# A change to a kernel

A Trainium2 kernel in raw Bass. Each change is traced through the code before it is run; then its result is given, and at the end why.

## The inputs

From the reference program:

~~~python
D_MODEL = 1024
BATCH = 1
SEQ = 512
DEPTH = 2
N_META = 16
BLOCK = 128
EPS = 1e-6
FOX_HEADS = 8
FOX_HEAD_DIM = 64
MLA_HEADS = 8
MLA_Q_RANK = 256
MLA_KV_RANK = 128
MLA_NOPE_DIM = 64
MLA_ROPE_DIM = 32
MLA_V_DIM = 64
ROPE_THETA = 10000.0
SWA_Q_HEADS = 8
SWA_KV_HEADS = 2
SWA_HEAD_DIM = 64
WINDOW = 128
N_BRANCH = 3
BRANCH_WIDTH = FOX_HEADS * FOX_HEAD_DIM
D_FF = 2816
CONV_WIDTH = 3
IN_SPLITS = (FOX_HEADS * FOX_HEAD_DIM, FOX_HEADS * FOX_HEAD_DIM, FOX_HEADS * FOX_HEAD_DIM, FOX_HEADS,
             MLA_Q_RANK, MLA_KV_RANK, MLA_ROPE_DIM,
             SWA_Q_HEADS * SWA_HEAD_DIM, SWA_KV_HEADS * SWA_HEAD_DIM, SWA_KV_HEADS * SWA_HEAD_DIM,
             N_BRANCH * D_MODEL)
IN_WIDTH = sum(IN_SPLITS)
kernel_name = 'hybrid_fox_mla_swa_convffn'
_drawn_inputs = setup_inputs
def setup_inputs(seed: int = 0) -> dict:
    key = jax.random.key(seed)
    ks = jax.random.split(key, 23)
    f32 = jnp.float32
    nrm = lambda k, shape, s: jax.random.normal(k, shape, f32) * s
    gain = lambda k, shape: 1.0 + 0.1 * jax.random.normal(k, shape, f32)
    return {
        'x': nrm(ks[0], (BATCH, SEQ, D_MODEL), 1.0),
        'meta_tokens': nrm(ks[1], (N_META, D_MODEL), 1.0),
        'norm1_g': gain(ks[2], (DEPTH, D_MODEL)),
        'w_in': nrm(ks[3], (DEPTH, D_MODEL, IN_WIDTH), D_MODEL ** -0.5),
        'fox_forget_b': 3.0 + 0.1 * jax.random.normal(ks[4], (DEPTH, FOX_HEADS), f32),
        'fox_q_g': gain(ks[5], (DEPTH, FOX_HEAD_DIM)),
        'fox_k_g': gain(ks[6], (DEPTH, FOX_HEAD_DIM)),
        'mla_q_a_g': gain(ks[7], (DEPTH, MLA_Q_RANK)),
        'mla_w_q_up': nrm(ks[8], (DEPTH, MLA_Q_RANK, MLA_HEADS * (MLA_NOPE_DIM + MLA_ROPE_DIM)), MLA_Q_RANK ** -0.5),
        'mla_kv_a_g': gain(ks[9], (DEPTH, MLA_KV_RANK)),
        'mla_w_kv_up': nrm(ks[10], (DEPTH, MLA_KV_RANK, MLA_HEADS * (MLA_NOPE_DIM + MLA_V_DIM)), MLA_KV_RANK ** -0.5),
        'mla_q_g': gain(ks[11], (DEPTH, MLA_NOPE_DIM + MLA_ROPE_DIM)),
        'mla_k_g': gain(ks[12], (DEPTH, MLA_NOPE_DIM + MLA_ROPE_DIM)),
        'swa_q_g': gain(ks[13], (DEPTH, SWA_HEAD_DIM)),
        'swa_k_g': gain(ks[14], (DEPTH, SWA_HEAD_DIM)),
        'swa_sinks': nrm(ks[15], (DEPTH, SWA_Q_HEADS), 0.5),
        'w_branch': nrm(ks[16], (DEPTH, N_BRANCH, BRANCH_WIDTH, D_MODEL), BRANCH_WIDTH ** -0.5),
        'w_o': nrm(ks[17], (DEPTH, D_MODEL, D_MODEL), D_MODEL ** -0.5),
        'norm2_g': gain(ks[18], (DEPTH, D_MODEL)),
        'ffn_w_up': nrm(ks[19], (DEPTH, D_MODEL, 2 * D_FF), D_MODEL ** -0.5),
        'ffn_conv_w': nrm(ks[20], (DEPTH, CONV_WIDTH, 2 * D_FF), CONV_WIDTH ** -0.5),
        'ffn_conv_b': nrm(ks[21], (DEPTH, 2 * D_FF), 0.02),
        'ffn_w_down': nrm(ks[22], (DEPTH, D_FF, D_MODEL), D_FF ** -0.5),
    }
def setup_inputs(seed=0):
    import zlib
    import numpy as np
    out = dict(_drawn_inputs(seed))
    spreads = {}
    factors = {'fox_forget_b': 31.056,
     'mla_q_a_g': 4.684,
     'mla_kv_a_g': 2.97,
     'mla_q_g': 4.521,
     'mla_k_g': 4.714,
     'swa_q_g': 2.956,
     'swa_k_g': 2.999,
     'swa_sinks': 26.602,
     'ffn_conv_b': 2.684,
     'fox_k_g': 3.095}
    for name, (base, spread) in spreads.items():
        noise = np.random.default_rng([zlib.crc32(name.encode()), seed]).standard_normal(out[name].shape)
        drawn = base * np.exp(spread * noise) if base else spread * noise
        out[name] = jnp.asarray(drawn.astype(out[name].dtype))
    for name, factor in factors.items():
        out[name] = (out[name] * factor).astype(out[name].dtype)
    return out
~~~

## The kernel

This version passes the check below. Parts that the changes do not touch are left out, as marked.

~~~python
import concourse.bass as bass
import numpy as np
from concourse import mybir
F32 = mybir.dt.float32
F32R = mybir.dt.float32r
ALU = mybir.AluOpType
ACT = mybir.ActivationFunctionType
P = 128
D = 1024
DEPTH = 2
SEQ = 512
META = 16
# ... lines 13 to 28 left out
JOBS = [(FOX, p) for p in range(PAIRS)] + [(SWA, p) for p in range(PAIRS)] + [(MLA, p) for p in range(PAIRS)]
# ... lines 30 to 52 left out
CC_ID = 0
CC_ONE = CC_ID + P
CC_PAIR = CC_ONE + P
CC_GF = CC_PAIR + P
CC_ZERO = CC_GF + GAINS
CC_FIRST = CC_ZERO + 1
CC_CS = CC_FIRST
CC_WIDE = CC_CS + T
CC_SWM = CC_WIDE + WIDE
CC_BAND = CC_SWM + SWM
CC_TRI = CC_BAND + 1
# ... lines 64 to 69 stand in the diff
G_STORED_IN_H = {4: 0, 5: 1, 6: 4, 7: 5}
Y_LAST = [4, 5, 6, 7, 0, 1, 2, 3]
STAT_LAG = 2
NORM_LAG = 4
RS_LEAD = 17
BEGIN = [65, 94, 122, 161, 192, 222, 250, 282, 319, 354, 384, 429]
ORDER = 'fk0 gF0 fv0 fq1 fk1 gF1 fk2 fq2 fv1 fk3 fv2 fq3 gF2 sq0 sk gF3 fv3 gF4 sq1 sq2 sv gF6 gF5 yF0 gF7 cq0 cq1 yF1 sq3 yF2 yF3 ckv yF4 yF6 mq0 yF5 mv0 mq1 yF7 gS0 mk0 gS2 mv1 mq2 gS1 gS3 mq3 yS0 mk1 yS1 mq4 gS4 mv2 mq5 yS2 gS5 mk2 gS6 mq6 yS3 gS7 mq7 yS4 yS7 yS5 mk3 gM0 mv3 gM6 gM4 yS6 gM1 gM5 gM7 gM2 gM3'
# ... lines 77 to 82 left out
ZEROS = 10
ZERO_AT = 17
FIRST_STAT = 1
FIRST_LEAD = 16
# ... lines 87 to 93 stand in the diff
    c[:, CC_ID:CC_ID + P] = np.eye(P)
    c[:, CC_ONE:CC_ONE + P] = 1.0
    c[:HD, CC_PAIR:CC_PAIR + HD] = 1.0
    c[HD:, CC_PAIR + HD:CC_PAIR + P] = 1.0
# ... lines 98 to 133 left out
        self.sem = nc.alloc_semaphore(name)
# ... lines 135 to 137 left out
    def tick(self, key, by=1):
        self.n += by
        self.marks[key] = self.n
        return by
    def at(self, *key):
        return self.known[key] if self.known else 1
class Tile:
    def __init__(self, kind, m, i):
        self.kind, self.m, self.i = kind, m, i
        self.nk = BLOCKS[kind]
        self.slot = i % 2
        self.freed = None
        self.joint = None
        self.n = None
        self.raw = None
def mixer_plan():
    tiles, order, start, end = [], [], {}, {}
    def tile(kind, m=0):
        t = Tile(kind, m, len(tiles))
        tiles.append(t)
# ... lines 158 to 166 left out
        kind, m = name.rstrip("0123456789"), int("0" + name.lstrip("abcdefghijklmnopqrstuvwxyzFSM"))
# ... lines 168 to 175 left out
    for s in range(2):
        mine = [t for t in tiles if t.slot == s]
        for before, after in zip(mine, mine[1:]):
            next_in_slot[before.i] = start[after.i]
    end_of = {(t.kind, t.m): end[t.i] for t in tiles}
# ... lines 181 to 183 left out
    def place(step):
        return step + ({"bank": None, "before": []},)
    raws = 0
    for t in tiles:
        if t.kind in NORMED:
            t.raw = raws % 3
            raws += 2 if t.kind == "mq" else 1
    normed = 0
    for t in tiles:
        e = end[t.i]
        put(e, 0, "done", t)
        if t.kind in NORMED:
            t.n = normed
            normed += 1
            if t.kind == "cq":
                if t.m == 0:
                    continue
                t.joint = tiles[t.i - 1]
            late = LATE.get(t.kind, 0)
# ... lines 203 to 209 stand in the diff
            job = t.m + job if job is not None else 2 * PAIRS + t.m // 2 if t.kind == "mq" else None
            if job is not None and job >= 2:
                at = max(at, BEGIN[job - 2] + ST_END)
            put(at, 6, "newton", t)
            put(at + 1, 6, "norm", t, 0)
            if t.kind in ("cq", "mk"):
                put(at + 2, 6, "norm", t, 1)
            if t.kind == "mq":
# ... lines 218 to 220 left out
            if t.kind == "mk" and t.m == 0:
                put(e - RS_LEAD, 4, *place(("RS", 0)))
                put(e - RS_LEAD + 1, 4, *place(("RS", 1)))
        if t.kind in ("fv", "sv", "mv"):
            late = LATE.get(t.kind, 0)
# ... lines 226 to 230 left out
        if t.kind == "ff":
            put(e + FIRST_STAT, -1, "layer stat", True)
            put(e - 6, -1, "layer stat", False)
            for step, at, rank in zip(("decay", "decay2", "extras", "extras2", "rope", "rope2"), START, (1, 7, 8, 4, 8, 8)):
                put(e + at, rank, step, 0)
            for n in range(ZEROS):
                put(ZERO_FIRST[n], 8, "zero", 0, n)
                put(ZERO_FIRST[-1] + 2 + 2 * n, 8, "zero", 1, n)
                put(ZERO_AT + ZERO_STEP * n, 8, "first zero", n)
# ... lines 240 to 246 left out
    for j, (br, p) in enumerate(JOBS):
        b = BEGIN[j]
        if br == MLA:
            if p < 2:
                put(b - M_LEAD - 9, 4, "ones", j)
# ... lines 252 to 279 left out
    plan = {"tiles": tiles, "order": order}
    for engine in ("pe", "dve", "act", "pool", "sp"):
# ... lines 282 to 284 left out
    turn, holder = 0, [None, None, None]
    for s in plan["pe"]:
        kind = s[0]
# ... lines 288 to 312 left out
        holder[turn] = takes
# ... lines 314 to 318 left out
        if t.kind in ("g", "y"):
# ... lines 320 to 334 left out
def build(nc, W, H, PRM, CST, POS, OUT, SCR, counts):
    plan = mixer_plan()
    tiles, order = plan["tiles"], plan["order"]
    LB = len(PLAN)
    at = [(nc.sbuf_base + 63) // 64 * 64]
# ... lines 340 to 381 left out
    at[0] = act_at
# ... lines 383 to 385 left out
    at[0] = mixer_end
    rawt = sb("rawt", [P, 3, T])
    sq_at = at[0]
    sq = sb("sq", [P, 2, T])
# ... lines 390 to 401 left out
    hsq = sq
# ... lines 403 to 406 left out
    cst = sb("cst", [P, CC_ALL])
    exact = sb("exact", [P, 2, P], F32R, offset=cst_at + 4 * CC_ONE)
# ... lines 409 to 416 left out
    unit = sb("unit", [P, 2])
    assert at[0] <= nc.sbuf_usable_end, (at[0], nc.sbuf_usable_end)
    ps = [nc.alloc_psum_tensor(f"ps{i}", [P, 1024], F32) for i in range(4)]
    banks = [ps[2][:, 0:512], ps[2][:, 512:1024], ps[3][:, 0:512]]
# ... lines 421 to 426 stand in the diff
    sq_lo = sqr[:, 1, :]
    cs = cst[:, CC_CS:CC_CS + T]
    CENTRE = 512 - TH
    SLOTS = (2, 3, 0, 1)
    DN_SLOTS = (2, 3, 0, 1, 0, 1, 2, 3)
    def full(slot):
        return ps[slot][:, CENTRE:CENTRE + T]
    def last_bank(m):
        return ps[SLOTS[m // 2]][:, m % 2 * 512:m % 2 * 512 + SEQ]
    def half(slot, j):
        return ps[slot][:, CENTRE + j * TH:CENTRE + (j + 1) * TH]
    signals = []
    def S(name):
        s = Signal(nc, name, counts)
        signals.append(s)
        return s
    s_first = nc.alloc_semaphore("first_constants_loaded")
# ... lines 444 to 453 left out
    residual_updated = S("residual_updated")
    residual_squared = S("residual_squared")
    sum_ready = S("sum_squares_ready")
    high_ready = S("high_part_ready")
    low_ready = S("low_part_ready")
# ... lines 459 to 466 stand in the diff
    layer_scale = S("layer_scale_ready")
    values_scaled = S("values_scaled")
    raw_taken = S("tile_scaled_down")
    query_turned = S("query_turned")
# ... lines 471 to 529 left out
    act_high = S("gated_high_part")
    act_low = S("gated_low_part")
    dve_step = S("dve_step")
    act_step = S("act_step")
    pool_step = S("pool_step")
# ... lines 535 to 540 stand in the diff
        if t.kind in NORMED:
            if t.kind == "cq" and t.m == 0:
                return copied, (t.i,)
            return (stat_copied if t.kind == "mq" else stat_taken), (t.i,)
        if t.kind in ("fv", "sv"):
# ... lines 546 to 552 left out
    for a, b in zip(tiles, tiles[2:]):
        previous[b.i] = a
    value_sets = ["fv0", "fv1", "fv2", "fv3", "sv0", "sv1", "mv0", "mv1", "mv2", "mv3"]
    def value_set(br, p):
        return value_sets.index({FOX: f"fv{p}", SWA: f"sv{p // 2}", MLA: f"mv{p}"}[br])
# ... lines 558 to 561 left out
    last_y = {t.m[0]: t.i for t in tiles if t.kind == "y"}
    stat_before, low_before, raw_before = {}, {}, {}
    prior, held, raws = None, {}, {}
    for t in tiles:
        if t.kind not in NORMED:
            continue
        places = [t.raw, (t.raw + 1) % 3] if t.kind == "mq" else [t.raw]
        raw_before[t.i] = [raws[i] for i in places if i in raws]
        for i in places:
            raws[i] = t.i
        if t.kind == "cq" and t.m == 0:
# ... lines 573 to 575 left out
        slots = (0, 1) if t.kind in ("cq", "mk") else (0,) if t.kind == "ckv" else (t.n % 2,)
# ... lines 577 to 602 left out
    def max_ranges(br, part):
        b = int(part[0])
        q = slice(META + (b - 1) * P, META + b * P)
        if part == "4a":
            return q, [(1, TH, 0)], cst[:, CC_WIDE:CC_WIDE + TH]
# ... lines 608 to 630 left out
    with block as blk:
        @blk.sync
        def _(sp):
# ... lines 634 to 647 left out
            sp.dma_start(cst[:, 0:CC_FIRST], CST[:, 0:CC_FIRST]).then_inc(s_first, 16)
            sp.dma_start(cst[:, CC_FIRST:CC_ALL], CST[:, CC_FIRST:CC_ALL]).then_inc(s_cst, 16)
# ... lines 650 to 652 left out
            for l in range(DEPTH):
# ... lines 654 to 677 left out
                last = len(JOBS) - 1
                sp.wait_ge(scores_ready.sem, scores_ready.at(l, last, 1, 4))
# ... lines 680 to 696 left out
        def _(pool):
            began = {"last": None}
            def settled():
                if began["last"]:
                    sem, n = began["last"]
# ... lines 702 to 717 left out
            def fill(t, lo, hi, i, e, c0, c1, value, by=1):
# ... lines 719 to 722 left out
                began["last"] = (pool_step.sem, pool_step.n)
# ... lines 724 to 733 left out
            began["last"] = (pool_step.sem, pool_step.n)
# ... lines 735 to 740 left out
            for l in range(DEPTH):
                n_blocks = 0
                for s in plan["pool"]:
# ... lines 744 to 762 left out
                    elif s[0] == "zero values":
# ... lines 764 to 768 left out
                        began["last"] = (pool_step.sem, pool_step.n)
# ... lines 770 to 772 left out
                        began["last"] = (pool_step.sem, pool_step.n)
# ... lines 774 to 792 left out
                    elif s[0] == "extras2":
# ... lines 794 to 800 left out
                        for e in range(2):
# ... lines 802 to 805 left out
                            began["last"] = (pool_step.sem, pool_step.n)
                            if br == SWA and p < 2:
# ... lines 808 to 810 left out
                                began["last"] = (pool_step.sem, pool_step.n)
# ... lines 812 to 819 left out
                    elif s[0] == "high":
                        t = s[1]
                        if t.kind in ("fq", "sq"):
                            j = FIRST_JOB[SWA if t.kind == "sq" else FOX] + t.m
                            i = j % 2
                            for e in range(2):
# ... lines 826 to 828 left out
                                nc.gpsimd.tensor_tensor(yq[own, i, e, :], q32[own, t.n % 2, :],
                                                        xq[own, i, e, :].bitcast(F32), ALU.subtract).then_inc(
                                    query_low.sem, query_low.tick((l, j, e)))
                                began["last"] = (query_low.sem, query_low.n)
                        elif t.kind == "fk":
                            j = t.m
                            i = j % 2
                            for e in range(2):
# ... lines 837 to 839 left out
                                nc.gpsimd.tensor_tensor(yk[other, i, e, 1:T + 1], q32[own, t.n % 2, :],
                                                        xk[own, i, e, 1:T + 1].bitcast(F32), ALU.subtract).then_inc(
                                    key_low.sem, key_low.tick((l, j, e)))
                                began["last"] = (key_low.sem, key_low.n)
                        elif t.kind == "sk":
                            pool.wait_ge(key_high.sem, key_high.at(l, "sk"))
                            settled()
                            nc.gpsimd.tensor_tensor(skl[:, :], q32[:, t.n % 2, :], skh[:, :].bitcast(F32),
                                                    ALU.subtract).then_inc(key_low.sem, key_low.tick((l, "sk")))
                            began["last"] = (key_low.sem, key_low.n)
                        elif t.kind == "cq":
                            for k in range(2):
                                pool.wait_ge(latent_high.sem, latent_high.at(l, "lat", k))
                                settled()
                                nc.gpsimd.tensor_tensor(latl[:, k, :], q32[:, k, :], lath[:, k, :].bitcast(F32),
                                                        ALU.subtract).then_inc(
                                    latent_ready.sem, latent_ready.tick((l, k)))
                                began["last"] = (latent_ready.sem, latent_ready.n)
                        elif t.kind == "ckv":
                            pool.wait_ge(latent_high.sem, latent_high.at(l, "lat", 2))
                            settled()
                            nc.gpsimd.tensor_tensor(latl[:, 2, :], q32[:, 0, :], lath[:, 2, :].bitcast(F32),
                                                    ALU.subtract).then_inc(
                                latent_ready.sem, latent_ready.tick((l, 2)))
                            began["last"] = (latent_ready.sem, latent_ready.n)
                        elif t.kind == "mq":
# ... lines 866 to 868 left out
                            nc.gpsimd.tensor_tensor(yq[0:MQ, j % 2, e, :], q32[0:MQ, t.n % 2, :],
                                                    xq[0:MQ, j % 2, e, :].bitcast(F32), ALU.subtract).then_inc(
                                query_low.sem, query_low.tick((l, j, e)))
                            began["last"] = (query_low.sem, query_low.n)
                        elif t.kind == "mk":
                            j = FIRST_JOB[MLA] + t.m
                            for e in range(2):
                                pool.wait_ge(key_high.sem, key_high.at(l, j, e))
                                settled()
                                nc.gpsimd.tensor_tensor(yk[0:MQ, j % 2, e, 1:T + 1], q32[0:MQ, e, :],
                                                        xk[0:MQ, j % 2, e, 1:T + 1].bitcast(F32),
                                                        ALU.subtract).then_inc(
                                    key_low.sem, key_low.tick((l, j, e)))
                                began["last"] = (key_low.sem, key_low.n)
                    elif s[0] == "head copy":
# ... lines 884 to 886 left out
                        nc.gpsimd.tensor_tensor(otl[:, ot_at(j), :], oraw[:, :], oth[:, ot_at(j), :].bitcast(F32),
                                                ALU.subtract).then_inc(heads_low.sem, heads_low.tick((l, j)))
                        began["last"] = (heads_low.sem, heads_low.n)
# ... lines 890 to 892 left out
        def _(act):
# ... lines 894 to 903 left out
            def guess_root(n, bias):
                follows(nc.scalar.activation(square[:, :], ssum[:, :], ACT.Ln, scale=1.0 / n, bias=bias))
                follows(nc.scalar.activation(rstd[:, :], square[:, :], ACT.Exp, scale=-0.5))
                return nc.scalar.activation(square[:, :], rstd[:, :], ACT.Square)
            def rsqrt_guess(key, slot, n):
                act.wait_ge(stat_ready.sem, stat_ready.at(*key))
                copy(ssum[:, :], full(slot)).then_inc(stat_copied.sem, stat_copied.tick(key))
# ... lines 911 to 919 left out
            for k in range(KD):
# ... lines 921 to 923 left out
                nc.scalar.activation(merged[:, k, :], h[:, k, :], ACT.Square).then_inc(
                    residual_squared.sem, residual_squared.tick((-1, "dn", k)))
            for l in range(DEPTH):
                for s in plan["act"]:
                    if s[0] == "layer stat":
                        if s[1] != (l == 0):
                            continue
                        logarithms()
                        act.wait_ge(ready_made.sem, ready_made.at())
                        rsqrt_guess((l, "n1"), 2, D).then_inc(guess_ready.sem, guess_ready.tick((l, "n1")))
                    elif s[0] == "done":
# ... lines 935 to 954 stand in the diff
                                act.wait_ge(heads_low.sem, heads_low.at(l - 1, len(JOBS) - 1))
                            copy(oraw[0:HEADS, :], full(t.slot)[0:HEADS, :]).then_inc(
                                logit_taken.sem, logit_taken.tick((l,)))
                            copy(krt[HD:P, :], full(t.slot)[HD:P, :]).then_inc(
                                rope_copied.sem, rope_copied.tick((l,)))
                        elif t.kind == "mv":
# ... lines 961 to 964 left out
                            copy(vt[:, 1:T + 1], full(t.slot)).then_inc(
                                values_copied.sem, values_copied.tick((l, t.kind, t.m)))
                    elif s[0] == "stat":
# ... lines 968 to 970 left out
                        if stat_before[t.i] is not None:
# ... lines 972 to 974 left out
                        if t.kind == "mq":
                            ins = rsqrt_guess((l, t.i), t.slot, n)
                        else:
                            act.wait_ge(stat_taken.sem, stat_taken.at(l, t.i))
                            ins = guess_root(n, epsb[:, 0:1] if t.kind == "mk" else 0.0)
# ... lines 980 to 1006 left out
                    elif s[0] == "high":
                        t = s[1]
                        here = q32[:, t.n % 2, :]
                        j = {"fq": 0, "fk": 0, "sq": PAIRS, "mk": 2 * PAIRS}.get(t.kind, -1)
                        j = FIRST_JOB[MLA] + t.m // 2 if t.kind == "mq" else t.m + j if j >= 0 else None
                        if j is not None:
# ... lines 1013 to 1018 left out
                        if t.kind in ("fq", "sq", "fk"):
# ... lines 1020 to 1032 left out
                        elif t.kind == "sk":
                            act.wait_ge(raw_taken.sem, raw_taken.at(l, t.i))
                            copy(skh[:, :], here).then_inc(key_high.sem, key_high.tick((l, "sk")))
                        elif t.kind == "cq":
                            for k in range(2):
                                act.wait_ge(raw_taken.sem, raw_taken.at(l, t.joint.i if k == 0 else t.i))
# ... lines 1039 to 1054 left out
                    elif s[0] == "kfill":
# ... lines 1056 to 1059 left out
                        act.wait_ge(key_low.sem, key_low.at(l, "sk"))
# ... lines 1061 to 1071 left out
                    elif s[0] == "rope":
                        act.wait_ge(rope_scaled.sem, rope_scaled.at(l))
                        nc.scalar.activation(krr[ROPE:HD, :], krt[HD:MQ, :], ACT.Square).then_inc(
# ... lines 1075 to 1081 left out
                    elif s[0] in ("VT", "VE"):
                        t, second, place = s[1], s[2], s[3]
                        n = value_sets.index(f"{t.kind}{t.m}") + second
                        last = s[0] == "VE"
# ... lines 1086 to 1134 left out
                    elif s[0] == "ST":
# ... lines 1136 to 1140 left out
                        before = pt_before(j, e, t)
                        if before is not None:
                            act.wait_ge(product_done.sem, product_done.at(l, *before))
# ... lines 1144 to 1171 left out
                def square_residual(which, k):
# ... lines 1173 to 1175 left out
                    nc.scalar.activation(hsq[:, k % 2, :], h[:, k, :], ACT.Square).then_inc(
# ... lines 1177 to 1211 left out
        def _(pe):
# ... lines 1213 to 1218 left out
            def gemm(n, slot, x_hi, x_lo, first, last, skip=0):
                a_hi, a_lo = weights(n)
                parts = [(half(slot, 0)[:, skip:TH], slice(skip, TH)), (half(slot, 1), slice(TH, T))]
                for j, (out, sl) in enumerate(parts):
                    a = nc.tensor.matmul(out, a_hi, x_hi[:, sl], start=first, stop=False)
# ... lines 1224 to 1226 left out
                for out, sl in parts:
                    ins = nc.tensor.matmul(out, a_lo, x_hi[:, sl], start=False, stop=last)
                return ins
            def gemm_in_bank(n, out, x_hi, x_lo, first, last):
                a_hi, a_lo = weights(n)
                a = nc.tensor.matmul(out, a_hi, x_hi, start=first, stop=False)
# ... lines 1233 to 1235 left out
                return nc.tensor.matmul(out, a_lo, x_hi, start=False, stop=last)
            def stat(slot, rhs, lhs, first=True, last=True):
                for j in range(2):
                    ins = nc.tensor.matmul(half(slot, j), lhs, rhs[:, j * TH:(j + 1) * TH], start=first, stop=last)
                return ins
            def bank_free(l, place):
                for name, key in place["before"]:
                    pe.wait_ge(by_name[name].sem, by_name[name].at(l, *key))
            for l in range(DEPTH):
# ... lines 1245 to 1248 left out
                for s in plan["pe"]:
                    if s[0] == "block":
# ... lines 1251 to 1258 left out
                        if t.kind == "mq":
                            pe.wait_ge(latent_ready.sem, latent_ready.at(l, k))
                            x_hi, x_lo = lath[:, k, :], latl[:, k, :]
                        elif t.kind in ("mk", "mv"):
                            pe.wait_ge(latent_ready.sem, latent_ready.at(l, 2))
                            x_hi, x_lo = lath[:, 2, :], latl[:, 2, :]
                        elif t.kind == "y":
                            j = FIRST_JOB[t.m[0]] + k
                            if j not in seen:
                                pe.wait_ge(heads_low.sem, heads_low.at(l, j))
                                seen.add(j)
# ... lines 1270 to 1272 left out
                        ins = gemm(l * LB + n_blocks, t.slot, x_hi, x_lo, k == 0, k == t.nk - 1,
                                   two_before if t.kind in ("g", "y") else 0)
                        n_blocks += 1
                        if k == t.nk - 1:
                            ins.then_inc(tile_ready.sem, tile_ready.tick((l, t.i)))
                    elif s[0] == "layer stat":
                        if s[1] != (l == 0):
# ... lines 1280 to 1296 stand in the diff
                            stat_ready.marks[(l, "sq", t.n - 1)] = stat_ready.n
                    elif s[0] == "RS":
                        j, place = s[1], s[2]
                        pe.wait_ge(rope_squared.sem, rope_squared.at(l))
                        bank_free(l, place)
                        nc.tensor.matmul(banks[place["bank"]][:, 0:TH], ones[ROPE:HD, :],
# ... lines 1303 to 1323 left out
                    elif s[0] in ("M", "MM"):
# ... lines 1325 to 1330 left out
                        if s[0] == "MM":
                            for e in range(2):
                                rows = rows_of(br, e)[0]
                                ins = nc.tensor.matmul(bank[0:META, 32 * e:32 * e + META], xq[rows, i, e, 0:META],
                                                       xk[rows, i, e, 1:1 + META], start=True, stop=True)
                            ins.then_inc(scores_made.sem, scores_made.tick((l, j, 1, "0")))
                        else:
                            e, part = s[2], s[3]
                            rows = rows_of(br, e)[0]
# ... lines 1340 to 1352 left out
                            for k0, nk, col in ranges:
                                ins = nc.tensor.matmul(bank[:, col:col + nk], xq[rows, i, e, q],
                                                       xk[rows, i, e, k0:k0 + nk], start=True, stop=True)
# ... lines 1356 to 1365 left out
                    elif s[0] in ("STM", "ST"):
# ... lines 1367 to 1382 left out
                        for e in range(2) if s[0] == "STM" else (s[2],):
# ... lines 1384 to 1390 left out
                            rows = rows_of(br, e)[1]
# ... lines 1392 to 1454 left out
                for m in range(2, KD):
                    slot = SLOTS[m % 4]
# ... lines 1457 to 1465 left out
                for t in range(2 * FT):
                    slot = SLOTS[t % 4]
# ... lines 1468 to 1480 left out
                    if t == 0:
                        pe.wait_ge(sum_ready.sem, sum_ready.at(l, "wo", KD - 1))
                        pe.wait_ge(residual_updated.sem, residual_updated.at(l, "wo", KD - 1))
                        stat(1, hsum[:, :], ones).then_inc(stat_ready.sem, stat_ready.tick((l, "n2")))
                for m in range(KD):
                    slot = DN_SLOTS[m]
# ... lines 1487 to 1500 left out
                    else:
                        before = max(i for i in range(m) if DN_SLOTS[i] == slot)
                        pe.wait_ge(residual_updated.sem, residual_updated.at(l, "dn", before))
# ... lines 1504 to 1511 left out
        def _(dve):
# ... lines 1513 to 1526 left out
            def newton(l, name, n, has_eps=False, out=rstd):
# ... lines 1528 to 1530 left out
                else:
                    ins = nc.vector.scalar_tensor_tensor(out=square[:, :], in0=ssum[:, :], scalar=n * EPS,
                                                         in1=square[:, :], op0=ALU.add, op1=ALU.mult)
                step(ins, l, "newton", name)
                nc.vector.scalar_tensor_tensor(out=out[:, :], in0=square[:, :], scalar=-3.0 * n, in1=rstd[:, :],
                                               op0=ALU.add, op1=ALU.mult).then_inc(
                    normed.sem, normed.tick((l, name)))
                dve.wait_ge(normed.sem, normed.at(l, name))
            def low_input(l, k):
                dve.wait_ge(high_ready.sem, high_ready.at(l, "n1", k))
                nc.vector.scalar_tensor_tensor(out=xl[:, k, :], in0=h[:, k, :], scalar=prm[:, l, PC_N1 + k:PC_N1 + k + 1],
                                               in1=xh[:, k, :].bitcast(F32), op0=ALU.mult, op1=ALU.subtract).then_inc(
                    low_ready.sem, low_ready.tick((l, "n1", k)))
            def low_of_merged(l, d):
                dve.wait_ge(merged_high.sem, merged_high.at(l, d))
                nc.vector.tensor_tensor(ml[:, d, :], merged[:, d, :], mh[:, d, :].bitcast(F32),
                                        ALU.subtract).then_inc(merged_low.sem, merged_low.tick((l, d)))
            def sum_square(l, which, k):
# ... lines 1549 to 1553 left out
                else:
                    dve.wait_ge(sum_ready.sem, sum_ready.at(l, which, k - 1))
                    nc.vector.tensor_tensor(hsum[:, :], hsum[:, :], squares, ALU.add).then_inc(
                        sum_ready.sem, sum_ready.tick((l, which, k)))
            def low_parts_taken(l, t):
                for b, i in low_before[t.i]:
                    if b.kind in ("fq", "sq"):
                        j = FIRST_JOB[SWA if b.kind == "sq" else FOX] + b.m
# ... lines 1562 to 1566 left out
                    elif b.kind == "sk":
                        dve.wait_ge(key_low.sem, key_low.at(l, "sk"))
                    elif b.kind in ("cq", "ckv"):
                        dve.wait_ge(latent_ready.sem, latent_ready.at(l, 2 if b.kind == "ckv" else i))
                    elif b.kind == "mq":
                        dve.wait_ge(query_low.sem, query_low.at(l, FIRST_JOB[MLA] + b.m // 2, b.m % 2))
                    else:
                        dve.wait_ge(key_low.sem, key_low.at(l, FIRST_JOB[MLA] + b.m, i))
            nc.vector.memset(epsb[:, :], EPS)
# ... lines 1576 to 1584 stand in the diff
                if k == 0:
                    high_part(0)
                    dve.wait_ge(s_hi, 1)
                    nc.vector.tensor_tensor(wl[0][:, :], raw[:, 0, :], wh[0][:, :].bitcast(F32), ALU.subtract).then_inc(
                        s_lo, 1)
# ... lines 1590 to 1595 left out
            for k in range(KD - 4, KD):
                sum_square(-1, "dn", k)
            dve.wait_ge(s_first, 16)
            for l in range(DEPTH):
                nc.vector.tensor_tensor(gain[:, l, :], prm[:, l, 0:GAINS], cst[:, CC_GF:CC_GF + GAINS], ALU.mult)
# ... lines 1601 to 1606 stand in the diff
                    if s[0] == "block":
                        advance(l, n_blocks)
                        n_blocks += 1
                    elif s[0] == "layer stat":
                        if s[1] != (l == 0):
                            continue
                        newton(l, "n1", D, out=lrstd)
                        nc.vector.tensor_scalar(teps[:, :], ssum[:, :], EPS / D, EPS * EPS, ALU.mult, ALU.add).then_inc(
                            layer_scale.sem, layer_scale.tick((l,)))
                        dve.wait_ge(layer_scale.sem, layer_scale.at(l))
# ... lines 1617 to 1631 stand in the diff
                        dve.wait_ge(squared.sem, squared.at(l, t.i))
                        nc.vector.tensor_tensor(sq_lo[rows, :], sq[rows, 1, :], sq_hi[rows, :].bitcast(F32),
                                                ALU.subtract).then_inc(
                            squares_split.sem, squares_split.tick((l, t.i)))
                    elif s[0] == "stat":
                        t = s[1]
                        if t.kind == "mk":
                            dve.wait_ge(stat_ready.sem, stat_ready.at(l, t.i))
                            dve.wait_ge(rope_summed.sem, rope_summed.at(l, 1))
                            dve.wait_ge(raw_taken.sem, raw_taken.at(l, stat_before[t.i]))
                            nc.vector.tensor_tensor(ssum[:, :], full(t.slot), rope_sum, ALU.add).then_inc(
                                stat_taken.sem, stat_taken.tick((l, t.i)))
                        elif t.kind != "mq":
                            dve.wait_ge(stat_ready.sem, stat_ready.at(l, t.i))
                            if stat_before[t.i] is not None:
                                dve.wait_ge(raw_taken.sem, raw_taken.at(l, stat_before[t.i]))
                            nc.vector.scalar_tensor_tensor(
                                out=ssum[:, :], in0=teps[:, :], scalar=float(MEAN_OF[t.kind]), in1=full(t.slot),
                                op0=ALU.mult, op1=ALU.add).then_inc(stat_taken.sem, stat_taken.tick((l, t.i)))
                    elif s[0] == "done":
                        t = s[1]
                        src = full(t.slot)
                        if t.kind in ("fv", "sv"):
# ... lines 1655 to 1662 left out
                        elif t.kind == "g":
# ... lines 1664 to 1666 left out
                            elif t.m[0] != FOX:
                                before = gate_before(t.m)
                                if before is None:
                                    dve.wait_ge(key_filled.sem, key_filled.at(l, FIRST_JOB[SWA] + 3))
                                else:
                                    dve.wait_ge(gate_used.sem, gate_used.at(l, "sum", *before))
# ... lines 1673 to 1675 left out
                        elif t.kind == "mq":
                            dve.wait_ge(tile_ready.sem, tile_ready.at(l, t.i))
                            main, turned = rawt[:, t.raw, :], rawt[:, (t.raw + 1) % 3, :]
                            for before in raw_before[t.i]:
                                dve.wait_ge(raw_taken.sem, raw_taken.at(l, before))
                            nc.vector.tensor_tensor(turned[HD:MQ, :], src[MQ:P, :], gq[MQ:P, :], ALU.mult)
                            dve.wait_ge(squared.sem, squared.at(l, t.i))
                            nc.vector.tensor_tensor(main[0:MQ, :], src[0:MQ, :], gq[0:MQ, :], ALU.mult).then_inc(
                                query_turned.sem, query_turned.tick((l, t.i)))
                        elif t.kind == "y":
# ... lines 1686 to 1689 left out
                            nc.vector.scalar_tensor_tensor(out=gate, in0=gate, scalar=1.0, in1=src, op0=ALU.add,
# ... lines 1691 to 1693 left out
                            if br != FOX:
                                nc.vector.tensor_tensor(merged[:, d, :], merged[:, d, :], gate, ALU.add).then_inc(
# ... lines 1696 to 1708 left out
                    elif s[0] == "decay2":
# ... lines 1710 to 1718 left out
                        nc.vector.tensor_tensor(nd[0:HEADS, 1, :], nld, nd[0:HEADS, 0, :].bitcast(F32),
                                                ALU.subtract).then_inc(decay_ready.sem, decay_ready.tick((l,)))
                    elif s[0] == "turn":
# ... lines 1722 to 1724 left out
                        nc.vector.tensor_tensor(main[HD:MQ, :], main[HD:MQ, :], turned[HD:MQ, :], ALU.add).then_inc(
# ... lines 1726 to 1762 left out
                    elif s[0] == "rope":
                        gk, first = gsb[:, 2, :], gsb[:, 3, :]
# ... lines 1765 to 1771 left out
                    elif s[0] == "rope2":
                        gk, first = gsb[:, 2, :], gsb[:, 3, :]
# ... lines 1774 to 1779 left out
                    elif s[0] in ("M", "MM"):
# ... lines 1781 to 1795 left out
                        else:
# ... lines 1797 to 1812 left out
                            nc.vector.tensor_tensor_reduce(sc, sc, mask, -1.0, start, ALU.add, ALU.min, dst).then_inc(
                                max_taken.sem, max_taken.tick((l, j, e, part)))
                    elif s[0] == "STM":
# ... lines 1816 to 1822 left out
                        nc.vector.tensor_tensor(sc, sc, mask, ALU.add).then_inc(
                            meta_masked.sem, meta_masked.tick((l, j)))
                    elif s[0] == "ST":
# ... lines 1826 to 1835 left out
                        nc.vector.tensor_tensor(sc, sc, cst[0:nk, a:a + n], ALU.add).then_inc(
# ... lines 1837 to 1851 left out
                def residual(which, k, slot, scalar):
                    dve.wait_ge(tile_ready.sem, tile_ready.at(l, which, k))
                    nc.vector.scalar_tensor_tensor(out=h[:, k, :], in0=full(slot), scalar=scalar, in1=h[:, k, :],
                                                   op0=ALU.mult, op1=ALU.add).then_inc(
# ... lines 1856 to 1861 left out
                for m in range(KD):
# ... lines 1863 to 1867 left out
                    nc.vector.scalar_tensor_tensor(out=xl[:, m, :], in0=h[:, m, :],
                                                   scalar=gain[:, l, PC_N2 + m:PC_N2 + m + 1],
                                                   in1=xh[:, m, :].bitcast(F32), op0=ALU.mult, op1=ALU.subtract).then_inc(
# ... lines 1871 to 1873 left out
                for f in range(FT):
                    for side, dst in ((0, cg), (1, cv)):
# ... lines 1876 to 1890 left out
                        nc.vector.scalar_tensor_tensor(
                            out=dst[:, skip + 2:T], in0=src[:, skip:T - 2], scalar=prm[:, l, cw:cw + 1],
                            in1=dst[:, skip + 2:T], op0=ALU.mult, op1=ALU.add).then_inc(
# ... lines 1894 to 1900 left out
                    nc.vector.tensor_tensor(al[:, f, skip:T], cv[:, f % 2, skip:T], ah[:, f, skip:T].bitcast(F32),
                                            ALU.subtract).then_inc(act_low.sem, act_low.tick((l, f)))
                for m in range(KD):
                    advance_by(FT)
                    if l + 1 == DEPTH:
                        dve.wait_ge(tile_ready.sem, tile_ready.at(l, "dn", m))
                        nc.vector.tensor_tensor(h[:, m, META:T], last_bank(m), h[:, m, META:T], ALU.add).then_inc(
# ... lines 1908 to 1920 left out
        at = {"fq": O_FQ, "fk": O_FK, "fv": O_FV, "cq": O_CQ, "ckv": O_CKV, "sq": O_SQ, "sk": O_SK, "sv": O_SV}
# ... lines 1922 to 2011 left out
~~~

## The check

Each version is built for the chip and then run in the instruction-level simulator with its race detector on. The run must end, and the outputs must be finite and agree with the reference within bounds. A version can fail by a data race, a semaphore race, a deadlock, NaN or inf, wrong values, a read of memory that it has not written, or a refusal by the build. The simulator fills memory that was never written with NaN and refuses most reads of bytes that still belong to an earlier tile.

## Change 1, to the kernel above

~~~diff
--- before.py
+++ after.py
@@ -64,6 +64,7 @@
 CC_T0 = CC_BAND + 2 * P
 CC_ALL = CC_T0 + SEQ
 MEAN_OF = {"fq": HD, "fk": HD, "sq": HD, "sk": HD, "cq": 2 * P, "ckv": P, "mq": MQ, "mk": MQ}
+SPLIT_SQUARES = ('mk', 'sq')
 NORMED = ("fq", "fk", "sq", "sk", "cq", "ckv", "mq", "mk")
 BLOCKS = {"ff": KD, "fq": KD, "fk": KD, "fv": KD, "cq": KD, "ckv": KD, "sq": KD, "sk": KD, "sv": KD,
           "mq": 2, "mk": 1, "mv": 1, "g": KD, "y": PAIRS}
@@ -87,7 +88,7 @@
 FIRST_STEP = 0.8
 START = [12, 16, 4, 18, 21, 26, 11]
 LAG = {('dve', 'layer stat'): 1, ('dve', 'M'): 1, ('dve', 'MM'): 1, ('act', 'O'): -1, ('pool', 'high'): 2, ('act', 'head copy'): 1, ('act', 'tanh'): -1, ('dve', 'rope2'): 1, ('dve', 'decay'): 1, ('dve', 'rope'): 2, ('act', 'inverse'): 4, ('dve', 'heads'): 2, ('act', 'VT'): -1, ('dve', 'join'): 1, ('dve', 'VT'): 1, ('pe', 'MM'): 1, ('dve', 'turn'): 1}
-LATE = {'sk': 2, 'cq': 2, 'fv': 1}
+LATE = {'sk': 2, 'cq': 2, 'fv': 1, 'sq': 1}
 def constants():
     c = np.zeros((P, CC_ALL), np.float32)
     i = np.arange(P)[:, None]
@@ -203,7 +204,7 @@
             put(min(e + STAT_LAG + late, next_in_slot[t.i] - 1), 3, "stat", t)
             if t.joint:
                 put(e + 1, 3, "join", t)
-            else:
+            if t.kind in SPLIT_SQUARES:
                 put(e + 1, 3, "split", t)
             at = e + NORM_LAG + late
             job = {"fq": 0, "fk": 0, "sq": PAIRS, "mk": 2 * PAIRS}.get(t.kind)
@@ -421,6 +422,7 @@
     heads_out = ps[3][:, 512:1024]
     ident = cst[:, CC_ID:CC_ID + P]
     ones = exact[:, 0, :].bitcast(F32)
+    pair = exact[:, 1, :].bitcast(F32)
     ones_r = exact[:, 0, :]
     pair_r = exact[:, 1, :]
     sq_hi = sqr[:, 0, :]
@@ -459,8 +461,8 @@
     copied = S("tile_copied")
     squared = S("tile_squared")
     squares_joined = S("latent_squares_joined")
-    squares_rounded = S("latent_squares_rounded")
     squares_split = S("squares_split")
+    ones_rounded = S("ones_rounded")
     stat_ready = S("statistic_ready")
     guess_ready = S("rsqrt_guess_ready")
     stat_copied = S("statistic_copied")
@@ -535,6 +537,13 @@
     by_name = {"stat_copied": stat_copied, "values_ended": values_ended, "max_taken": max_taken, "shift_placed": shift_placed, "values_placed": values_placed,
                "meta_probs_ready": meta_probs_ready, "probs_ready": probs_ready,
                "meta_heads_copied": meta_heads_copied, "rope_summed": rope_summed}
+    square_before, holder = {}, [None, None]
+    for t in tiles:
+        if t.kind in NORMED:
+            places = (0, 1) if t.kind in SPLIT_SQUARES else (t.n % 2,)
+            square_before[t.i] = sorted({holder[p] for p in places if holder[p] is not None})
+            for p in places:
+                holder[p] = t.n
     def frees(t):
         if t.kind == "ff":
             return rope_copied, ()
@@ -935,20 +944,18 @@
                         t = s[1]
                         if t.kind in NORMED:
                             act.wait_ge(tile_ready.sem, tile_ready.at(l, t.i))
-                            if t.n >= 1 and not t.joint:
-                                act.wait_ge(stat_ready.sem, stat_ready.at(l, "sq", t.n - 1))
+                            for before in square_before[t.i]:
+                                act.wait_ge(stat_ready.sem, stat_ready.at(l, "sq", before))
                             rows = slice(0, MQ) if t.kind == "mq" else slice(0, P)
+                            if t.kind in SPLIT_SQUARES:
+                                nc.scalar.activation(sq_hi[rows, :], full(t.slot)[rows, :], ACT.Square)
+                            place = 1 if t.kind in SPLIT_SQUARES else t.n % 2
+                            nc.scalar.activation(sq[rows, place, :], full(t.slot)[rows, :],
+                                                 ACT.Square).then_inc(squared.sem, squared.tick((l, t.i)))
                             if t.kind != "mq":
                                 for before in raw_before[t.i]:
                                     act.wait_ge(raw_taken.sem, raw_taken.at(l, before))
                                 copy(rawt[:, t.raw, :], full(t.slot)).then_inc(copied.sem, copied.tick((l, t.i)))
-                            if t.kind == "cq":
-                                nc.scalar.activation(sq[:, 1 - t.m, :], full(t.slot),
-                                                     ACT.Square).then_inc(squared.sem, squared.tick((l, t.i)))
-                            else:
-                                nc.scalar.activation(sq_hi[rows, :], full(t.slot)[rows, :], ACT.Square)
-                                nc.scalar.activation(sq[rows, 1, :], full(t.slot)[rows, :],
-                                                     ACT.Square).then_inc(squared.sem, squared.tick((l, t.i)))
                         elif t.kind == "ff":
                             act.wait_ge(tile_ready.sem, tile_ready.at(l, t.i))
                             if l > 0:
@@ -1280,17 +1287,28 @@
                             continue
                         if l == 0:
                             pe.wait_ge(s_first, 16)
+                            pe.wait_ge(ones_rounded.sem, ones_rounded.at(0))
                         pe.wait_ge(sum_ready.sem, sum_ready.at(l - 1, "dn", KD - 1))
                         stat(2, hsum[:, :], ones).then_inc(stat_ready.sem, stat_ready.tick((l, "n1")))
                     elif s[0] == "stat":
                         t = s[1]
-                        pe.wait_ge(squares_split.sem, squares_split.at(l, t.i))
                         rows = slice(0, MQ) if t.kind == "mq" else slice(0, P)
+                        single = t.kind in ("cq", "mq", "ckv")
+                        if t.kind in SPLIT_SQUARES:
+                            pe.wait_ge(squares_split.sem, squares_split.at(l, t.i))
+                        else:
+                            pe.wait_ge(squared.sem, squared.at(l, t.i))
+                        if t.kind == "cq":
+                            pe.wait_ge(squares_joined.sem, squares_joined.at(l))
                         if t.kind == "mq":
                             pe.wait_ge(query_turned.sem, query_turned.at(l, t.i))
-                        lhs = ones_r if t.kind in ("cq", "mq", "ckv") else pair_r
-                        stat(t.slot, sq_hi[rows, :], lhs[rows, :], last=False)
-                        ins = stat(t.slot, sq_lo[rows, :], lhs[rows, :], first=False)
+                        if t.kind in SPLIT_SQUARES:
+                            lhs = ones_r if single else pair_r
+                            stat(t.slot, sq_hi[rows, :], lhs[rows, :], last=False)
+                            ins = stat(t.slot, sq_lo[rows, :], lhs[rows, :], first=False)
+                        else:
+                            lhs = ones if single else pair
+                            ins = stat(t.slot, sq[rows, t.n % 2, :], lhs[rows, :])
                         ins.then_inc(stat_ready.sem, stat_ready.tick((l, t.i)))
                         stat_ready.marks[(l, "sq", t.n)] = stat_ready.n
                         if t.kind == "cq":
@@ -1576,9 +1594,6 @@
             nc.vector.memset(nmx[:, :, :], 0.0)
             nc.vector.memset(nm0[:, :], 0.0)
             nc.vector.memset(ptm[:, :, :], 0.0)
-            dve.wait_ge(s_first, 16)
-            nc.vector.tensor_copy(ones_r, cst[:, CC_ONE:CC_ONE + P])
-            nc.vector.tensor_copy(pair_r, cst[:, CC_PAIR:CC_PAIR + P])
             dve.wait_ge(s_prm, 16)
             for k in range(KD):
                 low_input(0, k)
@@ -1601,6 +1616,10 @@
                 ins = nc.vector.tensor_scalar(nsink[:, l, :], prm[:, l, PC_SINK:PC_SINK + HEADS], -1.0, None, ALU.mult)
             ins.then_inc(ready_made.sem, ready_made.tick(()))
             dve.wait_ge(ready_made.sem, ready_made.at())
+            dve.wait_ge(s_first, 16)
+            nc.vector.tensor_copy(ones_r, cst[:, CC_ONE:CC_ONE + P])
+            nc.vector.tensor_copy(pair_r, cst[:, CC_PAIR:CC_PAIR + P]).then_inc(
+                ones_rounded.sem, ones_rounded.tick((0,)))
             for l in range(DEPTH):
                 n_blocks = 0
                 for s in plan["dve"]:
@@ -1617,15 +1636,8 @@
                     elif s[0] == "join":
                         t = s[1]
                         dve.wait_ge(squared.sem, squared.at(l, t.i))
-                        nc.vector.tensor_tensor(sq[:, 1, :], sq[:, 0, :], sq[:, 1, :], ALU.add).then_inc(
+                        nc.vector.tensor_tensor(sq[:, t.n % 2, :], sq[:, 0, :], sq[:, 1, :], ALU.add).then_inc(
                             squares_joined.sem, squares_joined.tick((l,)))
-                        dve.wait_ge(squares_joined.sem, squares_joined.at(l))
-                        nc.vector.tensor_copy(sq_hi[:, :], sq[:, 1, :]).then_inc(
-                            squares_rounded.sem, squares_rounded.tick((l,)))
-                        dve.wait_ge(squares_rounded.sem, squares_rounded.at(l))
-                        nc.vector.tensor_tensor(sq_lo[:, :], sq[:, 1, :], sq_hi[:, :].bitcast(F32),
-                                                ALU.subtract).then_inc(
-                            squares_split.sem, squares_split.tick((l, t.i)))
                     elif s[0] == "split":
                         t = s[1]
                         rows = slice(0, MQ) if t.kind == "mq" else slice(0, P)
~~~

### Trace

1. The hunks, in order.
 - Constants: `SPLIT_SQUARES = ('mk', 'sq')` is new, and `LATE` gains `'sq': 1`.
 - Plan: "split" is placed only for split kinds. "join" stays for the second cq.
 - Names: `pair` is added as the F32 view of `exact[:, 1, :]`.
 - Signals: `squares_rounded` goes and `ones_rounded` comes.
 - `square_before`: a table of the last normed tile to hold square places 0 and 1.
 - ACT "done": the waits use that table. The square now precedes the copy to `rawt` and goes to `sq[rows, place, :]`.
 - PE: layer stat waits `ones_rounded`. "stat" waits `squared` for unsplit kinds and multiplies `sq` by F32 `ones` or `pair`.
 - DVE start: the copies to `ones_r` and `pair_r` move after `ready_made`, and the second increments `ones_rounded`.
 - DVE "join": only the addition is left, into `sq[:, t.n % 2, :]`.

2. Step counts. For sq, `late` is now 1, so "stat" is asked at e + 2 + 1 = e + 3 and the norm at e + 4 + 1 = e + 5. "split" is at e + 1, ahead of the stat. For fq and fk, "stat" is at min(e + 2, next_in_slot - 1). The minimum keeps the stat ahead of the next tile of its slot. The order is kept.

3. Are the F32 operands legal? `ones` was already the lhs of `stat(2, hsum[:, :], ones)`, an fp32 matmul, and `pair` has the same shape and type. `sq[rows, t.n % 2, :]` is SBUF fp32 with rows 0:128 or 0:96. `stat` cuts it into two TH halves, and both operands have the same rows. In the split branch both operands stay F32R, and both accumulation ends stay: `last=False`, then `first=False`. The unsplit call uses the defaults `first=True, last=True`. Nothing here is refused.

4. Who writes `ones` and `pair` before PE reads them? DVE waits `s_first` at 16, copies both, and increments `ones_rounded` on the second copy. The Vector queue is FIFO, so the first copy is ahead. At l = 0 the layer stat waits s_first and `ones_rounded.at(0)`. `tick((0,))` stores key `(0,)`, and `at(0)` looks up `(0,)`. The keys agree. A tile stat that PE issues after the layer stat is covered. The place of tile zero against ff is in omitted lines, so that part stays undecided.

5. Do the square places collide? `sqr` may share bytes with `sq`; its allocation is left out. The table allows for sharing: a split kind takes places (0, 1).
 - n = 0 takes place 0 with no wait.
 - n = 1 takes place 1 with no wait.
 - n = 2 takes place 0 and waits for ("sq", 0).
 - For the cq pair at n = k and k + 1, cq0 writes place k % 2 and cq1 the other. The following tile k + 2 waits for key k, which PE sets through `stat_ready.marks[(l, "sq", t.n - 1)]` at the joint stat.
 - A split tile waits for both holders, and a successor waits for it.
 - In layer 1, tile zero's write has the same PE gate, `tile_ready`, as before. ACT is FIFO, so tile one comes later still.
 This is closed by the holder table.

6. Does "join" read complete data? It waits `squared.at(l, t.i)` of cq1. ACT squared cq0 earlier on its FIFO queue, so both places are written. PE then waits `squares_joined`. The old rounding and splitting go together with their only reader for this kind. Closed.

7. Next, the reordered ACT block. Formerly, for a tile such as fk:
 `copy(rawt[:, t.raw, :], full(t.slot)).then_inc(copied.sem, ...)`
 then the squares, the last of them incrementing `squared`. Now the square with its `squared` increment is issued first. Then come possible `raw_taken` waits, and then the copy with `copied`. Both read the same PSUM, `full(t.slot)`. The question is what keeps that PSUM intact until the copy has read it.

8. Who writes `full(t.slot)` next? PE "stat" does. `stat(t.slot, ...)` writes `half(slot, 0)` and `half(slot, 1)`, which are `ps[slot][:, CENTRE:CENTRE + T]`, exactly the bytes that the copy reads. The statistic replaces the projected tile in its own slot.

9. Which waits stand before it? The whole "stat" branch is printed. For fk it is `pe.wait_ge(squared.sem, squared.at(l, t.i))`. There is no wait on `copied`. In the old order `squared` followed the copy on a FIFO engine, and PE's `squares_split` came after `squared`, so the wait covered both reads. Now the increment fires when the square completes, and the copy is still behind it. The split kinds have the same hole: `squares_split` comes from DVE after `squared` alone. mq makes no ACT copy, and its `query_turned` wait covers the DVE reads.

10. Could another wait give the order by accident? A first fox tile ends at e, with its stat at e + 2. PE runs only a block or so of the next tile between them. Those blocks take weights whose splitting stands on DVE and Pool, and inputs prepared long before. Score jobs with ACT signals start only 16 steps (`FIRST_LEAD`) ahead of BEGIN = 65. The previous tile's guess stands at its own end + 2, ahead of this "done" on ACT. The next tile's entry waits on the other slot's release. No printed signal issued after this copy on ACT reaches PE before the stat. Some middle tiles may be covered by score traffic, but the early ones are not.

11. Numbers for a middle tile, the fourth raw use. `raw_before` holds the tile three uses back, so ACT passes a `raw_taken` wait between the square and the copy while PE is already free to go. For the first tiles the list is empty, and the copy merely follows the square. Even then PE's first matmul, released by the square's semaphore, meets an ACT read of the same bank and quadrant. The Trainium skill's PSUM page says a TensorE write and a ScalarE read of one bank and quadrant at the same time raise a collision, and that the guard must be per bank and quadrant.

12. Does the other use of the new order hold? `frees` for cq0 returns `copied`, which now comes after the square, so PE reuse of that slot waits for both reads. The norm reads `rawt` after a guess that ACT issues after the copy. These places are sound. The stat overwrite remains.

13. Ranking: the unordered pair is the ACT read of `full(t.slot)` into `rawt` against the PE stat matmuls into the same slot. It is there for each copied tile whose gap no other signal covers, starting with the first fox tiles of layer zero. Wrong values could follow from a late copy, but the race detector should report the pair first. The forecast is a data race.

Verdict before the run: it fails with a data race (chance of passing: 9 in 100).

### Result

The version failed with a data race.

~~~text
PsumBankConflict: PSUM bank conflict (core 0): PE WRITE(ps1) and the earlier Activation READ(ps1) both use PSUM bank 2, partitions 0-31, and nothing orders them: the earlier instruction is Activation instruction #25 and engine PE is only synchronized with Activation instructions through #24.
Prior Instruction I-3105 : ACT Activation out=[dt.float32@rawt_82_set:[[1584, 128], [1, 528]]] in=[dt.float32@ps1_set+248:[[1024, 128], [1, 528]], 0, 1, 0] func=ActivationFunctionType.Copy  update:S[tile_copied]++1
Current Instruction I-6405 :  PE Matmult wait:S[tile_squared]>=1 out=[dt.float32@ps1_set+248:[[1024, 128], [1, 264]]] in=[dt.float32@sq_83_set:[[1056, 128], [1, 264]], dt.float32@exact_97_set+128:[[256, 128], [1, 128]]] start_tensor_calc=True stop_tensor_calc=True tile_size=(128, 128) tile_position=(0, 0) 
~~~

## Trying a fix

Step 9 found this fault. The message fits it: PE's matmul into `ps1` waits only for `tile_squared` at 1, while Activation instruction #25, the `Copy` from `ps1` to `rawt`, comes later and increments `tile_copied`; PE is synchronized only through #24. PE must wait for that copy.

~~~diff
--- before.py
+++ after.py
@@ -1295,4 +1295,6 @@
                         rows = slice(0, MQ) if t.kind == "mq" else slice(0, P)
                         single = t.kind in ("cq", "mq", "ckv")
+                        if t.kind != "mq":
+                            pe.wait_ge(copied.sem, copied.at(l, t.i))
                         if t.kind in SPLIT_SQUARES:
                             pe.wait_ge(squares_split.sem, squares_split.at(l, t.i))
~~~

Every statistic of a copied kind, split or not, now follows the last ACT read of its slot; `mq` has no such copy and keeps `query_turned`. The key `(l, t.i)` is the one that `copied` ticks. The copy can stand behind `raw_taken` of an earlier tile, but the former order put the same dependency before `squared`, so no new deadlock is expected. What remains is a fault hidden behind the first, perhaps in the square places or in left-out readers. Chance of passing: 86 in 100.

The patched version passed the check.

The run confirms that waiting on `copied` orders the statistic behind the copy in the simulator, and that no further fault shows there; the patched version was not run on a chip. The patch cures the fault and keeps every line of the change. It gives up only the overlap of the statistic with the copy, which was the fault. Moving the copy back ahead of the squares would be another place to mend; no run tested that.

## Why change 1 failed

The deciding rule comes from the message: a wait orders PE only behind the Activation instructions up to the one that made the counted increment. Before the change the copy stood ahead of the squares on ACT, so `squared`, and `squares_split` behind it, covered both reads.

A chip could be harmed too. The Trainium skill's PSUM page says that a TensorE write meeting a ScalarE read in one bank and quadrant raises PSUM_COLLISION and can spoil the read. A later copy would take the statistic instead of the projection.

The trace in hindsight. The forecast before the first run was right. Steps 7 to 9 decided it and hold. The words "nothing orders them" settle for the reported tile step 10's question whether another signal orders the pair.

Step 2 is false in one number: for sq, e + 4 + 1 = e + 5 is the earliest step of "newton", and `put(at + 1, 6, "norm", t, 0)` puts the norm one step later, at e + 6 or after. The failure does not depend on it.

Step 4 left tile zero's order against ff to omitted lines, and step 10 partly rested on waits that are not printed. The patched version passed without a change to either place.

To carry over. When a change reorders two reads of one buffer on an engine, check that the waits ahead of the next write into that buffer cover the later of the two reads. The increment may come from that read itself or from an instruction that is ordered behind it.
